# A change to a kernel

A Trainium2 kernel in raw Bass. Each change is traced through the code before it is run; then its result is given, and at the end why.

## The inputs

From the reference program:

~~~python
D_MODEL = 2048
BATCH = 1
SEQ = 512
DEPTH = 1
GRID_W = 64
CTX_LEN = 256
HEAD_DIM = 128
A_Q_HEADS = 6
A_KV_HEADS = 2
B_Q_HEADS = 6
B_KV_HEADS = 2
CONV_CH = D_MODEL - (A_Q_HEADS + B_Q_HEADS) * HEAD_DIM
CONV_WIDTH = 3
WINDOW = 128
Q_BLOCK = 128
ROPE_BASE = 10000.0
ROPE_PAIRS = HEAD_DIM // 4
NORM_EPS = 1e-6
NEG_INF = -1e30
ATTN_SCALE = HEAD_DIM ** -0.5
FFN_HIDDEN = ((8 * D_MODEL + 3 * 256 - 1) // (3 * 256)) * 256
KV_W_A = A_KV_HEADS * HEAD_DIM
KV_W_B = B_KV_HEADS * HEAD_DIM
OFF_AK = 0
OFF_AV = OFF_AK + KV_W_A
OFF_BK = OFF_AV + KV_W_A
OFF_BV = OFF_BK + KV_W_B
KV_COLS = OFF_BV + KV_W_B
OFF_AQ = KV_COLS
OFF_BQ = OFF_AQ + A_Q_HEADS * HEAD_DIM
OFF_CONV = OFF_BQ + B_Q_HEADS * HEAD_DIM
IN_COLS = OFF_CONV + 3 * CONV_CH
N_MOD = 6
kernel_name = "hybrid_parallel_groups_dit_block"
_drawn_inputs = setup_inputs
def setup_inputs(seed: int = 0) -> dict:
    key = jax.random.key(seed)
    ks = jax.random.split(key, 20)
    f32 = jnp.float32
    D, F, L = D_MODEL, FFN_HIDDEN, DEPTH
    def nrm(k, shape, scale):
        return jax.random.normal(k, shape, f32) * scale
    return {
        "x": nrm(ks[0], (BATCH, SEQ, D), 1.0),
        "c": nrm(ks[1], (BATCH, D), 1.0),
        "ctx": nrm(ks[2], (BATCH, CTX_LEN, D), 1.0),
        "c_ctx": nrm(ks[3], (D,), 1.0),
        "w_ada": nrm(ks[4], (L, D, N_MOD * D), D ** -0.5),
        "b_ada": nrm(ks[5], (L, N_MOD * D), 0.01),
        "g_mix_pre": 1.0 + nrm(ks[6], (L, D), 0.02),
        "g_mix_post": 1.0 + nrm(ks[7], (L, D), 0.02),
        "g_ffn_pre": 1.0 + nrm(ks[8], (L, D), 0.02),
        "g_ffn_post": 1.0 + nrm(ks[9], (L, D), 0.02),
        "w_in": nrm(ks[10], (L, D, IN_COLS), D ** -0.5),
        "q_norm": 1.0 + nrm(ks[11], (L, HEAD_DIM), 0.02),
        "k_norm": 1.0 + nrm(ks[12], (L, HEAD_DIM), 0.02),
        "sink": nrm(ks[13], (L, B_Q_HEADS), 1.0),
        "conv_w": nrm(ks[14], (L, CONV_WIDTH, CONV_CH), CONV_WIDTH ** -0.5),
        "w_out": nrm(ks[15], (L, D, D), D ** -0.5),
        "w_gate": nrm(ks[16], (L, D, F), D ** -0.5),
        "w_up": nrm(ks[17], (L, D, F), D ** -0.5),
        "w_down": nrm(ks[18], (L, F, D), F ** -0.5),
    }
def setup_inputs(seed=0):
    import zlib
    import numpy as np
    out = dict(_drawn_inputs(seed))
    spreads = {}
    factors = {'b_ada': 3.278,
     'g_mix_pre': 3.392,
     'g_mix_post': 4.75,
     'g_ffn_pre': 4.723,
     'g_ffn_post': 58.927,
     'q_norm': 35.022,
     'k_norm': 102.883,
     'sink': 8.0}
    for name, (base, spread) in spreads.items():
        noise = np.random.default_rng([zlib.crc32(name.encode()), seed]).standard_normal(out[name].shape)
        drawn = base * np.exp(spread * noise) if base else spread * noise
        out[name] = __import__('jax').numpy.asarray(drawn.astype(out[name].dtype))
    for name, factor in factors.items():
        out[name] = (out[name] * factor).astype(out[name].dtype)
    return out
~~~

## The kernel

This version passes the check below. Parts that the changes do not touch are left out, as marked.

~~~python
from contextlib import ExitStack
import concourse.bass as bass
from concourse import mybir
ALU = mybir.AluOpType
ACT = mybir.ActivationFunctionType
AX = mybir.AxisListType
F32 = mybir.dt.float32
F32R = mybir.dt.float32r
P = 128
D = 2048
KC = D // P
SEQ = 512
CTX = 256
TOK = SEQ + CTX
# ... lines 15 to 22 left out
UCOLS = 256
UCH = 4
UNIT = UCH * UCOLS
RING = 4
ADA0_UNITS = 64
KV_JOBS = 4
CONV_JOBS = 6
Q_JOBS = 6
IN_JOBS = KV_JOBS + CONV_JOBS + Q_JOBS
# ... lines 32 to 38 stand in the diff
U_C = U_IN + 4 * KV_JOBS
U_Q = U_C + 4 * CONV_JOBS
# ... lines 41 to 51 stand in the diff
BASE = 16512
R_H = BASE
R_C = R_H + 65536
R_QKV = R_C + 32768
R_STAGE = R_QKV + 49152
R_WHI = R_STAGE + 16384
# ... lines 58 to 67 stand in the diff
    v = u - FIRST
    return v % 2, first_fills(v % 2) + v // 2 + 1
def ada_steps(u):
    if u < U_C:
        return (1, 1, 2)[(u - U_IN - RING) % 3]
# ... lines 73 to 77 left out
def ffn_fills(slot):
    return first_fills(slot) + ((U_FFN - FIRST) // 2 if slot < 2 else 0)
def key_window(i):
    h, n = divmod(i, NQB)
# ... lines 82 to 85 left out
def hybrid_block(nc, a, out):
    ctx = ExitStack()
    def sb(name, shape, at, dt=F32):
        return nc.alloc_sbuf_tensor_at(name, shape, dt, offset=at)
    def sem(name):
        return ctx.enter_context(nc.semaphore(name))
    with ctx:
        PS = ctx.enter_context(nc.psum_tensor("PS", [P, 8, 512], F32))
        psf = PS[:, :, :].rearrange("p b n -> p (b n)")
# ... lines 95 to 101 stand in the diff
        fsum = sb("fsum", [P, SEQ], R_H + 4096)
        otok = sb("otok", [P, NQB, D], R_H + 32768)
        chi = sb("chi", [P, KC, CTX], R_C, F32R)
        clo = sb("clo", [P, KC, CTX], R_C + 16384, F32R)
        qraw = sb("qraw", [P, 2, SEQ], R_C)
        qsq = sb("qsq", [P, 2, SEQ], R_C + 4096)
        qsw = sb("qsw", [P, 2, SEQ], R_C + 8192)
        gpre = sb("gpre", [P, 4, SEQ], R_C + 12288)
        gpost = sb("gpost", [P, 4, SEQ], R_C)
        zpad = sb("zpad", [P, 4, SEQ + 2], R_C + 20480)
# ... lines 112 to 117 stand in the diff
        vv = sb("vv", [P, 6, 512], R_QKV + 36864)
        ktmp = sb("ktmp", [P, 8, TOK], R_QKV)
        xtok2 = sb("xtok2", [P, NQB, D], R_QKV)
        grow = sb("grow", [P, D], R_QKV + 32768)
        h2t = sb("h2t", [P, 3, SEQ], R_QKV + 32768)
        diag = sb("diag", [P, KC, P], R_QKV + 40960)
        facc = sb("facc", [P, KC, SEQ], R_QKV)
        hidhi = sb("hidhi", [P, 4, SEQ], R_QKV + 32768, F32R)
        hidlo = sb("hidlo", [P, 4, SEQ], R_QKV + 40960, F32R)
        stage = sb("stage", [P, RING, UNIT], R_STAGE)
        early = [sb(f"early{n}", [P, UNIT], R_C + o) for n, o in enumerate((8192, 12288, 24576, 28672))]
        whi = sb("whi", [P, RING, UNIT], R_WHI, F32R)
        wlo = sb("wlo", [P, RING, UNIT], R_WLO, F32R)
# ... lines 131 to 141 left out
        ident = small("ident", [P, P])
        ones = small("ones", [P, P])
        prob.append(sb("prob2", [P, TOK], at[0]))
# ... lines 145 to 151 left out
        silp = small("silp", [P, 64 + 124], F32R)
# ... lines 153 to 156 left out
        gain = small("gain", [P, 5, KC])
        xss = small("xss", [P, 4, 6])
# ... lines 159 to 161 left out
        ysq = small("ysq", [P, UCOLS])
# ... lines 163 to 176 left out
        v_ada = a["w_ada"].rearrange("(k p) n -> p k n", p=P)
        v_in = a["w_in"].rearrange("(k p) n -> p k n", p=P)
# ... lines 179 to 184 left out
        first_in = sem("first_in")
        const_in = sem("const_in")
        mask_in = sem("mask_in")
# ... lines 188 to 193 stand in the diff
        cols_ready = sem("cols_ready")
        silu_ready = sem("silu_ready")
        silp_ready = sem("silp_ready")
        hi_ready = sem("hi_ready")
        lo_ready = sem("lo_ready")
        unit_used = sem("unit_used")
        rms = sem("rms")
        xsq = sem("xsq")
        xhat = sem("xhat")
        x_turned = sem("x_turned")
        x_kept = sem("x_kept")
        row_kept = sem("row_kept")
        row_turned = sem("row_turned")
# ... lines 207 to 212 stand in the diff
        ada_kept = sem("ada_kept")
        mod_add = sem("mod_add")
        bank_act = sem("bank_act")
# ... lines 216 to 267 left out
        def first_slot(u):
            n = u % FIRST_RING
            return stage[:, n, :] if n < RING else early[n - RING][:, :]
        @block.sync
        def _(sp):
            def w_load(slot, src):
                sp.dma_start(stage[:, slot, :].rearrange("p (k n) -> p k n", k=UCH), src).then_inc(stage_in[slot], 16)
# ... lines 275 to 290 stand in the diff
                with sp.Fori(start, end) as j:
                    for q in range(4):
                        sp.wait_ge(lo_ready, U_IN - 1 + q + 4 * (job - start) + 4 * j)
                        w_load(q % 2, v_in[:, 4 * q:4 * q + 4, bass.ds(j * UCOLS, UCOLS)])
            with sp.Fori(0, OUT_JOBS) as j:
                for q in range(4):
                    k = UCH * OUT_ORDER[q]
                    src = v_out[:, k:k + UCH, bass.ds(j * UCOLS, UCOLS)]
                    sp.wait_ge(lo_ready, U_OUT - 1 + q + 4 * j)
                    w_load(q % 2, src)
            sp.wait_ge(lo_ready, U_FFN)
            sp.wait_ge(ada_used, 128)
            def ffn_loads(g):
                r = 0
                for pair in range(2):
                    for w in (v_gate, v_up):
                        for q in range(4):
                            sp.wait_ge(lo_ready, U_FFN - 3 + r + GROUP_UNITS * g)
                            w_load(r % RING, w[:, 4 * q:4 * q + 4, bass.ds(512 * g + UCOLS * pair, UCOLS)])
                            r += 1
                for d in range(8):
                    sp.wait_ge(lo_ready, U_FFN - 3 + r + GROUP_UNITS * g)
                    w_load(r % RING, v_down[:, bass.ds(4 * g, 4), UCOLS * d:UCOLS * d + UCOLS])
                    r += 1
            with sp.Fori(0, GROUPS) as g:
                ffn_loads(g)
            for t in range(NQB):
                sp.wait_ge(o_made, 2 * t + 2)
                sp.dma_start(o_tok[:, t, :], otok[:, t, :]).then_inc(stored, 16)
            sp.wait_ge(stored, 16 * NQB)
        @block.gpsimd
        def _(pool):
            nc.gpsimd.memset(ones[:], 1.0).then_inc(setup, 1)
            nc.gpsimd.memset(silp[:, :].bitcast(F32), 0.0).then_inc(setup, 1)
            ld = lambda dst, src: pool.dma_start(dst, src).then_inc(const_in, 16)
# ... lines 326 to 334 left out
                    ld(d[:, :, h, :], w[:, :, 1 - h, :])
            ld(cosT[:], a["rope_cos"])
            ld(sinT[:], a["rope_sin"])
# ... lines 338 to 344 stand in the diff
                pool.dma_start(stage[:, 2 + k % 2, :], v_ada[:, k, 4096:5120]).then_inc(ada_in[k % 2], 16)
            with pool.Fori(1, 8) as b:
                for k in range(KC):
                    pool.wait_ge(ada_used, k - 1 + 16 * b)
                    pool.dma_start(stage[:, 2 + k % 2, :], v_ada[:, k, bass.ds(4096 + 1024 * b, 1024)])\
# ... lines 350 to 353 left out
        def _(act):
            def copy_(dst, src):
                return nc.scalar.activation(dst, src, ACT.Copy)
            def split_hi(u, slot, count):
                act.wait_ge(stage_in[slot], 16 * count)
                act.wait_ge(unit_used, u - RING + 1)
                copy_(whi[:, u % RING, :], stage[:, slot, :]).then_inc(hi_ready, 1)
            def sqrt_(use, dst, src):
                act.wait_ge(rms, RSQRT_STEPS * use + 1)
                nc.scalar.activation(dst, src, ACT.Sqrt).then_inc(rms, 1)
            ld = lambda dst, src: act.dma_start(dst, src).then_inc(first_in, 16)
            ld(rows[96:112, 0, :], a["c"].rearrange("o (r n) -> (o r) n", n=P))
            ld(rows[112:128, 0, :], a["c_ctx"].rearrange("(r n) -> r n", n=P))
            ld(rows[0:96, 0, :], a["b_ada"].rearrange("(r n) -> r n", n=P))
            ld(ident[:], a["ident"])
            for t in range(6):
                src = a["x"][P * t:P * t + P, :] if t < 4 else a["ctx"][P * (t - 4):P * (t - 4) + P, :]
                act.dma_start(xtok[:, t, :], src).then_inc(x_in[t], 16)
# ... lines 372 to 380 stand in the diff
            def keep_x(g):
                c, t = divmod(g, 6)
                act.wait_ge(x_turned, g + 1)
                copy_(xT[:, 4 * c:4 * c + 4, P * t:P * t + P],
                      PS[:, 4 + g % 2, :].rearrange("p (c n) -> p c n", c=4)).then_inc(x_kept, 1)
            def h_upper(j):
                act.wait_ge(h_t, 2 * j + 1)
                copy_(hhi[:, j, :], xT[:, j, 0:SEQ]).then_inc(h_hi, 1)
                act.wait_ge(h_t, 2 * j + 2)
                copy_(chi[:, j, :], xT[:, j, SEQ:TOK]).then_inc(h_hi, 1)
            for u in range(FIRST):
                act.wait_ge(stage_in[u % FIRST_RING], 16 * (u // FIRST_RING + 1))
                if u >= RING:
                    act.wait_ge(unit_used, u - RING + 1)
                copy_(whi[:, u % RING, :], first_slot(u)).then_inc(hi_ready, 1)
                if 4 <= u < 16 and u % 2 == 0:
                    t = (u - 4) // 2
                    act.wait_ge(x_in[t], 16)
                    if t:
                        act.wait_ge(xsq, t)
                    nc.scalar.activation(junk[:], xtok[:, t, :], ACT.Square, accum_out=xss[:, 0, t:t + 1])\
                        .then_inc(xsq, 1)
                if u == X_TURN - 4:
                    sqrt_(0, xss[:, 2, :], xss[:, 1, :])
                if X_TURN + 3 <= u < X_TURN + 27:
                    keep_x(u - X_TURN - 3)
                if u in (19, 35, 51):
                    keep_row((u - 19) // 16)
# ... lines 409 to 417 stand in the diff
                for s in range(4):
                    act.dma_start(dst[32 * (s ^ 1):32 * (s ^ 1) + 32], src[32 * s:32 * s + 32]).then_inc(done, 16)
            def k_job(b):
                act.wait_ge(unit_used, U_IN + 8 * b + 4)
# ... lines 422 to 428 stand in the diff
                swap(ktmp[:, 7, 0:SEQ], ktmp[:, 0, 0:SEQ], kswap)
                if b == 0:
                    nc.scalar.activation(ktmp[:, 2, :], ktmp[:, 0, :], ACT.Square).then_inc(ksq, 1)
# ... lines 432 to 437 left out
            def v_job(b):
                act.wait_ge(unit_used, U_IN + 8 * b + 8)
                for t in (0, 4):
                    copy_(vv[:, t:t + 2, UCOLS * b:UCOLS * b + UCOLS],
                          PS[:, 3 + t // 2, :].rearrange("p (t n) -> p t n", t=2)).then_inc(bank_act, 1)
            def conv_job(j):
                act.wait_ge(unit_used, U_C + 4 * j + 4)
                if j == 4:
                    act.wait_ge(zdone, 2)
                for s in range(2):
                    c = 2 * (j % 2) + s
                    dst = (gpre[:, c, :], gpost[:, c, :], zpad[:, c, 1:SEQ + 1])[j // 2]
                    copy_(dst, PS[:, 2 * (j % 3) + s, :]).then_inc(bank_act, 1)
            def q_job(j):
                act.wait_ge(unit_used, U_Q + 4 * j + 4)
# ... lines 453 to 457 left out
                for s in range(2):
                    copy_(qraw[:, s, :], PS[:, 2 * (j % 3) + s, :]).then_inc(bank_act, 1)
# ... lines 460 to 466 left out
            for u in range(U_IN + 4, U_OUT + 4):
                e = u - 3
                if e == U_IN + 4:
                    k_job(0)
                if e == U_IN + 6:
                    sqrt_(1, ktmp[:, 5, :], ktmp[:, 4, :])
                if e == U_IN + 7:
                    k_swap_second(0)
                if e == U_IN + 8:
                    v_job(0)
                    sqrt_(2, ktmp[:, 5, :], ktmp[:, 4, :])
                if e == U_IN + 12:
                    k_job(1)
                if e == U_IN + 14:
                    k_swap_second(1)
                if e == U_IN + 16:
# ... lines 483 to 493 left out
            def exp_item(i):
# ... lines 495 to 503 left out
                nc.scalar.activation(prob[i % 3][:, 512 - w:TOK], psf[:, s0 + 512 - w:s0 + TOK], ACT.Exp,
# ... lines 505 to 508 left out
            def keep_pt(i):
                h, n = divmod(i, NQB)
# ... lines 511 to 516 left out
                if i == ADA_ITEM + KC - LAG:
                    copy_(adac[:], PS[:, 5, CTX:CTX + 8]).then_inc(ada_kept, 1)
                kept = pt[:, h % 2, :, P * n:P * n + P]
                turned = psf[:, 2048:2048 + TOK].rearrange("p (k n) -> p k n", n=P)
                if w == SEQ:
                    copy_(kept, turned).then_inc(pt_kept, 1)
                else:
                    copy_(kept[:, lo // P:(lo + w) // P], turned[:, lo // P:(lo + w) // P])
                    copy_(kept[:, 4:6], turned[:, 4:6]).then_inc(pt_kept, 1)
            def keep_conv_hi(c):
                act.wait_ge(conv_y, c + 1)
                copy_(hhi[:, 12 + c, :], gpre[:, c, :]).then_inc(o_hi, 1)
            def keep_o_hi(h):
                act.wait_ge(o_done, h + 1)
                copy_(hhi[:, h, :], PS[:, 6 + h % 2, :]).then_inc(o_hi, 1)
# ... lines 532 to 545 left out
            def y_squares(j):
                for t in range(NQB):
# ... lines 548 to 550 left out
                    nc.scalar.activation(ysq[:], ytok[:, t, UCOLS * j:UCOLS * j + UCOLS], ACT.Square,
                                         accum_out=yss[:, t, j:j + 1]).then_inc(y_sq, 1)
            def keep_gate_row(c):
                act.wait_ge(g_row, c + 1)
                copy_(grow[:, 512 * c:512 * c + 512], PS[:, 6 + c % 2, :]).then_inc(g_kept, 1)
            for u in range(U_OUT + 4, U_FFN + 4):
                e = u - 3
                if u < U_FFN:
                    split_hi(u, *slot_in(u))
                else:
                    act.wait_ge(stage_in[u - U_FFN], 16 * (ffn_fills(u - U_FFN) + 1))
                    act.wait_ge(unit_used, e)
                    copy_(whi[:, u % RING, :], stage[:, u - U_FFN, :]).then_inc(hi_ready, 1)
                if e in (U_OUT + 3, U_OUT + 4):
                    keep_gate_row(2 * (e - U_OUT - 3))
                    keep_gate_row(2 * (e - U_OUT - 3) + 1)
                if (e - U_OUT) % 4 == 0:
                    y_squares((e - U_OUT) // 4 - 1)
            sqrt_(4, tss[:, 0, 2, :], tss[:, 0, 1, :])
# ... lines 570 to 576 left out
            for j in range(KC):
# ... lines 578 to 583 left out
                copy_(hhi[:, j, :], h2t[:, j % 3, :]).then_inc(h2_hi, 1)
            def squares(d):
                act.wait_ge(unit_used, U_END - 8)
# ... lines 587 to 594 left out
            def keep_f(c):
                act.wait_ge(f_turned, c + 1)
                for t in range(2):
                    copy_(facc_tok[:, c, t, :], PS[:, 4 + t, :]).then_inc(f_kept_act, 1)
            def ffn(g, last):
                for r in range(GROUP_UNITS):
                    def silu(half):
                        act.wait_ge(unit_used, U_FFN + 1 + r + GROUP_UNITS * g)
# ... lines 603 to 605 left out
                    def upper(half):
                        for s in range(2):
                            act.wait_ge(hid_done, 4 * g + 2 * half + s + 1)
                            copy_(hidhi[:, 2 * half + s, :], sg[:, s, :]).then_inc(hid_hi, 1)
# ... lines 610 to 617 left out
                    if not (last and r >= GROUP_UNITS - RING):
                        act.wait_ge(stage_in[r % RING], 16 * (ffn_fills(r % RING) + r // RING + 2) + 96 * g)
                        act.wait_ge(unit_used, U_FFN + 1 + r + GROUP_UNITS * g)
                        copy_(whi[:, r % RING, :], stage[:, r % RING, :]).then_inc(hi_ready, 1)
# ... lines 622 to 626 left out
        def _(dve):
# ... lines 628 to 630 left out
                ins.then_inc(dchain, 1)
                return own[0]
            def link(ins):
                dve.wait_ge(dchain, mark(ins))
            def split_lo(u, slot):
                dve.wait_ge(hi_ready, u + 1)
                nc.vector.tensor_tensor(wlo[:, u % RING, :], stage[:, slot, :], whi[:, u % RING, :].bitcast(F32),
                                        ALU.subtract).then_inc(lo_ready, 1)
            def rsqrt_head(use, dst, sums, n):
                nc.vector.tensor_scalar(dst, sums, 1.0 / n, EPS, ALU.mult, ALU.add).then_inc(rms, 1)
            def rsqrt_tail(use, mean, root, tmp):
                n = RSQRT_STEPS * use + 2
                steps = (
# ... lines 644 to 659 left out
            parts = silp[:, 0:64].rearrange("p (k v) -> p k v", v=4)
            nc.vector.tensor_copy(parts[:, :, 0:2], silv).then_inc(silp_ready, 1)
            dve.wait_ge(silp_ready, 1)
            nc.vector.tensor_tensor(parts[:, :, 2:4], silv, parts[:, :, 0:2].bitcast(F32), ALU.subtract)\
                .then_inc(silp_ready, 1)
            def split_first(u):
                dve.wait_ge(hi_ready, u + 1)
                nc.vector.tensor_tensor(wlo[:, u % RING, :], first_slot(u), whi[:, u % RING, :].bitcast(F32),
                                        ALU.subtract).then_inc(lo_ready, 1)
            def first_mods(f):
                sums = PS[:, 6, 0:128].rearrange("p (k f c v) -> p k f c v", k=2, f=2, v=4)[:, :, f]
                m = msum[:, :, :].rearrange("p (k f c) v -> p k f c v", k=2, f=2)[:, :, f]
                part = lambda t: t.rearrange("p (k f c) -> p k f c", k=2, f=2)[:, :, f]
                dve.wait_ge(row_turned, 2 * f + 2)
# ... lines 674 to 683 left out
            def h_full(j):
                dve.wait_ge(x_kept, 6 * (j // 4) + 6)
                dve.wait_ge(mods, 4 * (j // 8) + 4)
                nc.vector.tensor_scalar(xT[:, j, 0:SEQ], xT[:, j, 0:SEQ], gain[:, 0, j:j + 1], modc[:, j:j + 1],
                                        ALU.mult, ALU.add).then_inc(h_t, 1)
                nc.vector.tensor_scalar(xT[:, j, SEQ:TOK], xT[:, j, SEQ:TOK], gain[:, 1, j:j + 1],
                                        modx[:, j:j + 1], ALU.mult, ALU.add).then_inc(h_t, 1)
            def h_lower(j):
                dve.wait_ge(h_hi, 2 * j + 1)
                nc.vector.tensor_tensor(hlo[:, j, :], xT[:, j, 0:SEQ], hhi[:, j, :].bitcast(F32), ALU.subtract)\
                    .then_inc(h_lo, 1)
                dve.wait_ge(h_hi, 2 * j + 2)
                nc.vector.tensor_tensor(clo[:, j, :], xT[:, j, SEQ:TOK], chi[:, j, :].bitcast(F32), ALU.subtract)\
                    .then_inc(h_lo, 1)
            for u in range(FIRST):
                split_first(u)
                if u == X_TURN:
                    dve.wait_ge(rows_turned, 2)
                    nc.vector.tensor_copy(colB[:], PS[:, 7, 128:208]).then_inc(cols_ready, 1)
                    dve.wait_ge(cols_ready, 2)
                if u == X_TURN - 5:
                    dve.wait_ge(xsq, 6)
# ... lines 706 to 720 stand in the diff
            split_lo(FIRST, 0)
            split_lo(FIRST + 1, 1)
            for j in range(8, KC):
                if j + 2 < KC:
                    h_full(j + 2)
                h_lower(j)
            seen = [0]
            def ada_step():
                n = seen[0]
                b, k = divmod(n, KC)
                seen[0] += 1
                w = stage[:, 2 + n % 2, :]
# ... lines 733 to 746 left out
            def k_job(b):
                dve.wait_ge(unit_used, U_IN + 8 * b + 4)
                nc.vector.tensor_copy(ktmp[:, 1, 0:SEQ], PS[:, 1, :]).then_inc(bank_dve, 1)
            def k_mean(s):
                dve.wait_ge(kstat, s + 1)
                rsqrt_head(1 + s, ktmp[:, 4, :], psf[:, 3072:3072 + TOK], P)
            def k_finish(b, s):
# ... lines 754 to 756 left out
                if b == 0:
# ... lines 758 to 762 left out
                    link(nc.vector.tensor_scalar(t[:, SEQ:TOK], raw[:, SEQ:TOK], kg, None, ALU.mult))
                    link(nc.vector.tensor_tensor(t[:, 0:SEQ], t[:, 0:SEQ], part, ALU.add))
                    nc.vector.tensor_tensor(res, t, ktmp[:, 5, :], ALU.mult).then_inc(kdone, 1)
                else:
# ... lines 767 to 769 left out
                    link(nc.vector.tensor_copy(res[:, SEQ:TOK], raw[:, SEQ:TOK]))
                    nc.vector.tensor_tensor(res[:, 0:SEQ], res[:, 0:SEQ], part, ALU.add).then_inc(kdone, 1)
            def v_job(b):
                dve.wait_ge(unit_used, U_IN + 8 * b + 8)
                nc.vector.tensor_copy(vv[:, 2:4, UCOLS * b:UCOLS * b + UCOLS],
# ... lines 775 to 801 left out
            for u in range(U_IN + 4, U_OUT + 4):
                e = u - 3
                if e == U_IN + 4:
                    k_job(0)
                if e == U_IN + 6:
                    k_mean(0)
                if e == U_IN + 7:
                    k_finish(0, 0)
                    k_mean(1)
                if e == U_IN + 8:
                    v_job(0)
                if e == U_IN + 9:
                    k_finish(0, 1)
                if e == U_IN + 12:
                    k_job(1)
                if e == U_IN + 14:
                    k_finish(1, 0)
                if e == U_IN + 15:
                    k_finish(1, 1)
                if e == U_IN + 16:
                    v_job(1)
                if e == U_C:
                    dve.wait_ge(unit_used, U_C)
# ... lines 825 to 900 left out
            def keep_conv_lo(c):
                dve.wait_ge(o_hi, c + 1)
                dve.wait_ge(conv_y, c + 1)
                nc.vector.tensor_tensor(hlo[:, 12 + c, :], gpre[:, c, :], hhi[:, 12 + c, :].bitcast(F32),
                                        ALU.subtract).then_inc(o_lo, 1)
# ... lines 906 to 930 left out
            def y_job(j):
                dve.wait_ge(unit_used, U_OUT + 4 * j + 4)
# ... lines 933 to 936 left out
            def y_gate(j):
                dve.wait_ge(y_sq, NQB * j + NQB)
                dve.wait_ge(g_kept, j // 2 + 1)
                y = ytok[:, :, UCOLS * j:UCOLS * j + UCOLS]
                g = grow[:, UCOLS * j:UCOLS * j + UCOLS].unsqueeze(1).broadcast_to([P, NQB, UCOLS])
                nc.vector.tensor_tensor(y, y, g, ALU.mult).then_inc(y_gated, 1)
            gate_diag()
            for u in range(U_OUT + 4, U_FFN + 4):
# ... lines 945 to 953 left out
                split_lo(u, slot_in(u)[0] if u < U_FFN else u - U_FFN)
# ... lines 955 to 970 left out
            for t in range(NQB):
                nc.vector.tensor_scalar(diag[:, t, :], ident[:], tss[:, 1, 2, t:t + 1], None, ALU.mult)\
                    .then_inc(x1_diag, 1)
            for j in range(KC):
                dve.wait_ge(h2_hi, j + 1)
                nc.vector.tensor_tensor(hlo[:, j, :], h2t[:, j % 3, :], hhi[:, j, :].bitcast(F32), ALU.subtract)\
# ... lines 977 to 992 left out
            def ffn(g, last):
                for r in range(GROUP_UNITS):
                    if r in (7, 15):
                        half = r // 8
                        dve.wait_ge(unit_used, U_FFN + 1 + r + GROUP_UNITS * g)
# ... lines 998 to 1001 left out
                        for s in range(2):
                            dve.wait_ge(hid_hi, 4 * g + 2 * half + s + 1)
                            nc.vector.tensor_tensor(hidlo[:, 2 * half + s, :], sg[:, s, :],
                                                    hidhi[:, 2 * half + s, :].bitcast(F32), ALU.subtract)\
                                .then_inc(hid_lo, 1)
                    if r >= 16:
                        d = r - 16
                        dve.wait_ge(unit_used, U_FFN + 1 + r + GROUP_UNITS * g)
# ... lines 1010 to 1017 left out
                    if not (last and r >= GROUP_UNITS - RING):
                        dve.wait_ge(hi_ready, U_FFN + RING + 1 + r + GROUP_UNITS * g)
                        nc.vector.tensor_tensor(wlo[:, r % RING, :], stage[:, r % RING, :],
                                                whi[:, r % RING, :].bitcast(F32), ALU.subtract).then_inc(lo_ready, 1)
# ... lines 1022 to 1041 left out
        def _(pe):
            mm = nc.tensor.matmul
            def three(dst, w, x, start, stop):
                (w_hi, w_lo), (x_hi, x_lo) = w, x
                mm(dst, w_hi, x_hi, start=start, stop=False)
                mm(dst, w_hi, x_lo, start=False, stop=False)
                return mm(dst, w_lo, x_hi, start=False, stop=stop)
            def wt(slot, k, s):
                n = slot * UNIT + k * UCOLS + s * P
                return (whi[:, :, :].rearrange("p r n -> p (r n)")[:, n:n + P],
                        wlo[:, :, :].rearrange("p r n -> p (r n)")[:, n:n + P])
            pe.wait_ge(first_in, 16 * N_FIRST)
            nc.tensor.transpose(PS[:, 7, 0:128], rows[:, 0, :], ident[:]).then_inc(rows_turned, 1)
            def turn_rows(b):
                pe.wait_ge(row_kept, b + 1)
                if b == 2:
                    pe.wait_ge(mods, 2)
                for q in range(8):
                    n = 4 * (8 * ADA0_BLOCKS[b] + q)
                    last = nc.tensor.transpose(PS[:, 6, n:n + 4], row4[:, P * q:P * q + P], ident[0:4, 0:4])
                last.then_inc(row_turned, 1)
            def turn_x(g):
                c, t = divmod(g, 6)
                pe.wait_ge(xhat, t + 1)
                if g >= 2:
# ... lines 1067 to 1107 stand in the diff
                    nc.tensor.transpose(PS[:, 7, 128:208], rows[0:80, 1, :], ident[0:80, 0:80]).then_inc(rows_turned, 1)
                if X_TURN <= u < X_TURN + 24:
# ... lines 1110 to 1116 stand in the diff
                for q in range(8):
                    last = mm(PS[:, bank, col + q:col + q + 1], acc[:, P * q:P * q + P], ones[:, 0:1], start=True, stop=True)
                last.then_inc(ada_sum, 1)
            def k_sum(s):
# ... lines 1121 to 1123 left out
                mm(PS[:, 6, :], ones[:], ktmp[:, 2 + s, 0:SEQ], start=True, stop=True)
                mm(PS[:, 7, 0:CTX], ones[:], ktmp[:, 2 + s, SEQ:TOK], start=True, stop=True).then_inc(kstat, 1)
            def v_units(b):
                for q in range(4):
                    u = U_IN + 8 * b + 4 + q
                    pe.wait_ge(lo_ready, u + 1)
                    for i in range(UCH):
                        k = UCH * q + i
                        w = (whi[:, u % RING, UCOLS * i:UCOLS * i + UCOLS],
                             wlo[:, u % RING, UCOLS * i:UCOLS * i + UCOLS])
                        for t in range(6):
                            if t < 4:
                                x = (hhi[:, k, P * t:P * t + P], hlo[:, k, P * t:P * t + P])
                            else:
                                x = (chi[:, k, P * (t - 4):P * (t - 3)], clo[:, k, P * (t - 4):P * (t - 3)])
                            last = three(PS[:, 3 + t // 2, UCOLS * (t % 2):UCOLS * (t % 2) + UCOLS], x, w,
                                         k == 0 and t % 2 == 0, k == KC - 1 and t % 2 == 1)
                    last.then_inc(unit_used, 1)
# ... lines 1142 to 1144 left out
                        pe.wait_ge(rms, 2 * RSQRT_STEPS + 1)
                        ada_reduce(0)
            def banks_empty(n_act, n_dve):
# ... lines 1148 to 1158 stand in the diff
            def product(banks, slot, q, first, last_, x=(hhi, hlo), chunk_ready=None):
                for i in range(UCH):
                    k = UCH * q + i
                    if chunk_ready:
                        chunk_ready(k)
                    for s in range(2):
                        last = three(PS[:, banks + s, :], wt(slot, i, s), (x[0][:, k, :], x[1][:, k, :]),
                                     first and i == 0, last_ and i == UCH - 1)
                return last
            def q_sum(j):
                pe.wait_ge(qsq_made, 2 * j + 2)
                for s in range(2):
                    for n in range(NQB):
                        c = NQB * (2 * j + s) + n
                        last = mm(PS[:, 7, c:c + 1], qsq[:, s, P * n:P * n + P], ones[:, 0:1], start=True, stop=True)
                last.then_inc(qsum, 1)
            def q_units(i3, sums):
                for r in range(3):
                    pe.wait_ge(bank_act, 4 + 2 * r + 6 * i3)
                    for q in range(4):
                        n = 4 * r + q
                        pe.wait_ge(lo_ready, U_C + 1 + n + 12 * i3)
                        product(2 * r, n % RING, q, q == 0, q == 3).then_inc(unit_used, 1)
# ... lines 1182 to 1191 left out
            def scores(i):
                h, n = divmod(i, NQB)
# ... lines 1194 to 1201 left out
                mm(psf[:, s0 + 512 - w:s0 + 512], qb, kT[:, kv, lo:lo + w], start=True, stop=True)
                mm(psf[:, s0 + 512:s0 + TOK], qb, kT[:, kv, SEQ:TOK], start=True, stop=True).then_inc(s_done, 1)
            def turn(i):
# ... lines 1205 to 1210 left out
                if i == ADA_ITEM + KC - LAG:
                    ada_reduce(5, 5, CTX)
                for k in range(w // P):
                    s = 512 - w + P * k
                    nc.tensor.transpose(psf[:, 2048 + lo + P * k:2048 + lo + P * k + P], prob[i % 3][:, s:s + P], ident[:])
                for k in range(2):
                    last = nc.tensor.transpose(PS[:, 5, P * k:P * k + P], prob[i % 3][:, 512 + P * k:640 + P * k], ident[:])
                last.then_inc(pt_turned, 1)
            def values(h, keys):
# ... lines 1220 to 1227 left out
                for k in keys:
                    every = h < A_HEADS or k >= 4
                    q0, q1 = (0, SEQ) if every else (P * max(k - 1, 0), P * min(k + 2, NQB))
                    last = mm(o[:, q0:q1], vv[:, k, P * kv:P * kv + P], pt[:, h % 2, k, q0:q1], start=(k == 4),
# ... lines 1232 to 1234 left out
            def out_unit(banks, q):
                k0 = UCH * OUT_ORDER[q]
                for i in range(UCH):
                    k = k0 + i
                    w = (whi[:, q, UCOLS * i:UCOLS * i + UCOLS], wlo[:, q, UCOLS * i:UCOLS * i + UCOLS])
                    for t in range(NQB):
                        o = (hhi[:, k, P * t:P * t + P], hlo[:, k, P * t:P * t + P])
                        last = three(PS[:, banks + t // 2, UCOLS * (t % 2):UCOLS * (t % 2) + UCOLS], o, w,
                                     (q, i, t % 2) == (0, 0, 0), (q, i, t % 2) == (3, UCH - 1, 1))
                last.then_inc(unit_used, 1)
            def first_out_unit(q, chunks):
                pe.wait_ge(lo_ready, U_OUT + 1 + q)
                pe.wait_ge(o_lo, chunks)
                out_unit(0, q)
            def gate_row(c):
# ... lines 1250 to 1252 left out
                for i in range(4):
                    last = mm(PS[:, 6 + c % 2, P * i:P * i + P], ones[:], diag[:, 4 * c + i, :], start=True, stop=True)
                last.then_inc(g_row, 1)
            for i in range(4 * HEADS + LAG):
                if i < 4 * HEADS:
                    scores(i)
                if i >= 6 and i % 4 != 1:
                    h, part = divmod(i - 6, 4)
# ... lines 1261 to 1276 left out
            with pe.Fori(0, 2) as i3:
                for r in range(3):
                    if r == 2:
                        pe.wait_ge(bank_dve, 4 + 2 + 6 * i3)
                    for q in range(4):
                        pe.wait_ge(lo_ready, U_OUT + 5 + 4 * r + q + 12 * i3)
# ... lines 1283 to 1285 left out
            for q in range(4):
                pe.wait_ge(lo_ready, U_FFN - 3 + q)
# ... lines 1288 to 1312 left out
            def ffn(g, first=False, last=False):
                r = 0
                for job in range(4):
# ... lines 1316 to 1322 left out
                    for q in range(4):
                        pe.wait_ge(lo_ready, U_FFN + 1 + r + GROUP_UNITS * g)
                        product(2 * (job % 2), r % RING, q, q == 0, q == 3, (hhi, hlo),
                                h2_chunk if first and job == 0 else None).then_inc(unit_used, 1)
                        r += 1
                for d in range(8):
# ... lines 1329 to 1332 left out
                    pe.wait_ge(lo_ready, U_FFN + 1 + r + GROUP_UNITS * g)
                    product(2 * (d % 2), r % RING, 0, True, True, (hidhi, hidlo),
                            (lambda i: pe.wait_ge(hid_lo, 1 + i + 4 * g)) if d == 0 else None).then_inc(unit_used, 1)
# ... lines 1336 to 1344 left out
            pe.wait_ge(f_sqsum, KC)
# ... lines 1346 to 1386 left out
~~~

## The check

Each version is built for the chip and then run in the instruction-level simulator with its race detector on. The run must end, and the outputs must be finite and agree with the reference within bounds. A version can fail by a data race, a semaphore race, a deadlock, NaN or inf, wrong values, a read of memory that it has not written, or a refusal by the build. The simulator fills memory that was never written with NaN and refuses most reads of bytes that still belong to an earlier tile.

## Change 1, to the kernel above

~~~diff
--- before.py
+++ after.py
@@ -32,7 +32,7 @@
 OUT_JOBS = 8
 GROUPS = FFN // (4 * P)
 GROUP_UNITS = 24
-U_IN = ADA0_UNITS
+U_IN = ADA0_UNITS - 2
 U_OUT = U_IN + 4 * IN_JOBS
 U_FFN = U_OUT + 4 * OUT_JOBS
 U_END = U_FFN + GROUPS * GROUP_UNITS
@@ -41,11 +41,12 @@
 RSQRT_STEPS = 7
 ADA0_BLOCKS = (0, 2, 1, 3)
 ADA0_BANK = (0, 2, 0, 4)
-EARLY_K = (54, 60)
-FIRST = ADA0_UNITS + len(EARLY_K)
+FIRST = ADA0_UNITS
 FIRST_RING = 8
 X_TURN = 22
 H_SPLIT = 48
+EARLY_LOAD = 40
+EARLY_PIECES = (54, 56, 58, 60, 62)
 ADA_ITEM = 4
 LAG = 2
 OUT_ORDER = (0, 3, 1, 2)
@@ -58,10 +59,6 @@
 R_WLO = R_WHI + 16384
 R_ACC = R_WLO + 16384
 R_SMALL = R_ACC + 4096
-def first_unit(u):
-    if u in EARLY_K:
-        return None, EARLY_K.index(u)
-    return divmod(u - sum(u > e for e in EARLY_K), KC)
 def first_fills(slot):
     return len(range(slot, FIRST, FIRST_RING))
 def slot_in(u):
@@ -95,7 +92,6 @@
         xtok = sb("xtok", [P, 6, D], R_H)
         junk = sb("junk", [P, D], R_H + 49152)
         row4 = sb("row4", [4, 1024], R_H + 57344)
-        xdiag = sb("xdiag", [P, 6, P], R_H + 61440)
         hhi = sb("hhi", [P, KC, SEQ], R_H, F32R)
         hlo = sb("hlo", [P, KC, SEQ], R_H + 32768, F32R)
         tsq = sb("tsq", [P, 2, SEQ], R_H)
@@ -112,6 +108,9 @@
         pt = sb("pt", [P, 2, 6, SEQ], R_C)
         prob = [sb(f"prob{n}", [P, TOK], R_C + 24576 + 3072 * n) for n in range(2)]
         ytok = sb("ytok", [P, NQB, D], R_C)
+        kstage = sb("kstage", [P, 2, UNIT], R_H + 49152)
+        khi = sb("khi", [P, 2, UNIT], R_H + 16384, F32R)
+        klo = sb("klo", [P, 2, UNIT], R_H + 24576, F32R)
         xT = sb("xT", [P, KC, TOK], R_QKV)
         qT = sb("qT", [P, HEADS, SEQ], R_QKV)
         kT = sb("kT", [P, 4, TOK], R_QKV + 24576)
@@ -188,6 +187,10 @@
         x_in = [sem(f"x_in{t}") for t in range(6)]
         x2_in = sem("x2_in")
         stage_in = [sem(f"stage_in{s}") for s in range(FIRST_RING)]
+        early_in = sem("early_in")
+        early_hi = sem("early_hi")
+        early_lo = sem("early_lo")
+        early_used = sem("early_used")
         ada_in = [sem(f"ada_in{s}") for s in range(2)]
         setup = sem("setup")
         rows_turned = sem("rows_turned")
@@ -207,6 +210,7 @@
         mods = sem("mods")
         h_t = sem("h_t")
         h_hi = sem("h_hi")
+        h_lo_pool = sem("h_lo_pool")
         h_lo = sem("h_lo")
         ada_used = sem("ada_used")
         ada_sum = sem("ada_sum")
@@ -275,16 +279,16 @@
             for u in range(FIRST):
                 if u >= FIRST_RING:
                     sp.wait_ge(lo_ready, u - FIRST_RING + 1)
-                b, k = first_unit(u)
-                if b is None:
-                    dst, src = (first_slot(u).rearrange("p (k n) -> p k n", k=UCH),
-                                v_in[:, UCH * k:UCH * k + UCH, 0:UCOLS])
-                else:
-                    n = 1024 * ADA0_BLOCKS[b]
-                    dst, src = first_slot(u), v_ada[:, k, n:n + 1024]
-                sp.dma_start(dst, src).then_inc(stage_in[u % FIRST_RING], 16)
+                b, k = divmod(u, KC)
+                n = 1024 * ADA0_BLOCKS[b]
+                sp.dma_start(first_slot(u), v_ada[:, k, n:n + 1024]).then_inc(stage_in[u % FIRST_RING], 16)
+                if u == EARLY_LOAD:
+                    sp.wait_ge(xsq, 6)
+                    for q in range(2):
+                        sp.dma_start(kstage[:, q, :].rearrange("p (k n) -> p k n", k=UCH),
+                                     v_in[:, UCH * q:UCH * q + UCH, 0:UCOLS]).then_inc(early_in, 16)
             for q in (2, 3):
-                sp.wait_ge(lo_ready, U_IN + q - 1)
+                sp.wait_ge(lo_ready, FIRST - FIRST_RING + q - 1)
                 w_load(q % 2, v_in[:, 4 * q:4 * q + 4, 0:UCOLS])
             for start, end, job in ((1, KV_JOBS, 1), (KV_JOBS + Q_JOBS, IN_JOBS, KV_JOBS),
                                     (KV_JOBS, KV_JOBS + Q_JOBS, KV_JOBS + CONV_JOBS)):
@@ -338,7 +342,14 @@
             ld(sinkc[:], a["sink"].rearrange("(o h) -> o h", o=1).broadcast_to([P, A_HEADS]))
             pool.dma_start(maskl[:], a["mask_left"]).then_inc(mask_in, 16)
             pool.dma_start(maskr[:], a["mask_right"]).then_inc(mask_in, 16)
-            pool.wait_ge(lo_ready, ADA0_UNITS)
+            for j in range(8):
+                pool.wait_ge(h_hi, 2 * j + 1)
+                nc.gpsimd.tensor_tensor(hlo[:, j, :], xT[:, j, 0:SEQ], hhi[:, j, :].bitcast(F32), ALU.subtract)\
+                    .then_inc(h_lo_pool, 1)
+                pool.wait_ge(h_hi, 2 * j + 2)
+                nc.gpsimd.tensor_tensor(clo[:, j, :], xT[:, j, SEQ:TOK], chi[:, j, :].bitcast(F32), ALU.subtract)\
+                    .then_inc(h_lo_pool, 1)
+            pool.wait_ge(lo_ready, FIRST - 4)
             for k in range(KC):
                 if k >= 2:
                     pool.wait_ge(ada_used, k - 1)
@@ -372,9 +383,8 @@
             act.wait_ge(cols_ready, 1)
             nc.scalar.activation(sil[:], cA, ACT.Silu).then_inc(silu_ready, 1)
             def keep_row(b):
-                last = [u for u in range(FIRST) if first_unit(u)[0] == b][-1]
                 n = 512 * ADA0_BANK[b]
-                act.wait_ge(unit_used, last + 1)
+                act.wait_ge(unit_used, KC * b + KC)
                 if b:
                     act.wait_ge(row_turned, b)
                 copy_(row4[:, :], psf[0:4, n:n + 1024]).then_inc(row_kept, 1)
@@ -409,9 +419,14 @@
                 if H_SPLIT <= u < H_SPLIT + 8:
                     act.wait_ge(x_turned, 24)
                     h_upper(u - H_SPLIT)
+                if u in (50, 52):
+                    act.wait_ge(early_in, 32)
+                    q = (u - 50) // 2
+                    copy_(khi[:, q, :], kstage[:, q, :]).then_inc(early_hi, 1)
             keep_row(3)
             for u in (FIRST, FIRST + 1):
                 split_hi(u, *slot_in(u))
+            act.wait_ge(early_used, 1)
             for j in range(8, KC):
                 h_upper(j)
             def swap(dst, src, done):
@@ -422,7 +437,7 @@
                 if b:
                     act.wait_ge(kdone, 2)
                 else:
-                    act.wait_ge(h_lo, 2 * KC)
+                    act.wait_ge(h_lo, 16)
                 copy_(ktmp[:, 0, 0:SEQ], PS[:, 0, :]).then_inc(bank_act, 1)
                 copy_(ktmp[:, 0:2, SEQ:TOK], PS[:, 2, :].rearrange("p (s n) -> p s n", s=2)).then_inc(bank_act, 1)
                 act.wait_ge(bank_act, 4 * b + 2)
@@ -706,15 +721,19 @@
                     rsqrt_head(0, xss[:, 1, :], xss[:, 0, :], D)
                 if u == X_TURN - 3:
                     rsqrt_tail(0, xss[:, 1, :], xss[:, 2, :], xss[:, 3, :])
-                    for t in range(6):
-                        nc.vector.tensor_scalar(xdiag[:, t, :], ident[:], xss[:, 2, t:t + 1], None, ALU.mult)\
-                            .then_inc(xhat, 1)
+                if X_TURN - 3 <= u < X_TURN + 3:
+                    t = u - X_TURN + 3
+                    nc.vector.tensor_scalar(xtok[:, t, :], xtok[:, t, :], xss[:, 2, t:t + 1], None, ALU.mult)\
+                        .then_inc(xhat, 1)
                 if u == 39:
                     first_mods(0)
                 if 40 <= u < 48:
                     h_full(u - 40)
-                if H_SPLIT <= u < H_SPLIT + 8:
-                    h_lower(u - H_SPLIT)
+                if u in (50, 52):
+                    q = (u - 50) // 2
+                    dve.wait_ge(early_hi, q + 1)
+                    nc.vector.tensor_tensor(klo[:, q, :], kstage[:, q, :], khi[:, q, :].bitcast(F32), ALU.subtract)\
+                        .then_inc(early_lo, 1)
             first_mods(1)
             h_full(8)
             h_full(9)
@@ -1067,41 +1086,52 @@
                     pe.wait_ge(x_kept, g - 1)
                 for i in range(4):
                     n = P * (4 * c + i)
-                    last = mm(PS[:, 4 + g % 2, P * i:P * i + P], xtok[:, t, n:n + P], xdiag[:, t, :],
-                              start=True, stop=True)
+                    last = nc.tensor.transpose(PS[:, 4 + g % 2, P * i:P * i + P], xtok[:, t, n:n + P], ident[:])
                 last.then_inc(x_turned, 1)
-            def k_unit(b, q, u, first):
+            def k_chunk(k, w, first):
+                if first and k < 8:
+                    pe.wait_ge(h_lo_pool, 2 * k + 2)
+                elif first:
+                    pe.wait_ge(h_lo, 2 * (k - 8) + 2)
+                for s in range(2):
+                    three(PS[:, s, :], w(s), (hhi[:, k, :], hlo[:, k, :]), k == 0, k == KC - 1)
+                    last = three(PS[:, 2, CTX * s:CTX * s + CTX], w(s), (chi[:, k, :], clo[:, k, :]),
+                                 (k, s) == (0, 0), (k, s) == (KC - 1, 1))
+                return last
+            def k_unit(b, q, first):
+                u = U_IN + 8 * b + q
                 pe.wait_ge(lo_ready, u + 1)
                 for i in range(UCH):
-                    k = UCH * q + i
-                    if first:
-                        pe.wait_ge(h_lo, 2 * k + 2)
-                    for s in range(2):
-                        w = wt(u % RING, i, s)
-                        three(PS[:, s, :], w, (hhi[:, k, :], hlo[:, k, :]), k == 0, k == KC - 1)
-                        last = three(PS[:, 2, CTX * s:CTX * s + CTX], w, (chi[:, k, :], clo[:, k, :]),
-                                     (k, s) == (0, 0), (k, s) == (KC - 1, 1))
+                    last = k_chunk(UCH * q + i, lambda s: wt(u % RING, i, s), first)
                 last.then_inc(unit_used, 1)
+            def early_chunk(k):
+                q, i = divmod(k, UCH)
+                if i == 0:
+                    pe.wait_ge(early_lo, q + 1)
+                    pe.wait_ge(row_kept, 3)
+                def w(s):
+                    n = UCOLS * i + P * s
+                    return khi[:, q, n:n + P], klo[:, q, n:n + P]
+                last = k_chunk(k, w, True)
+                if k == 7:
+                    last.then_inc(early_used, 1)
             pe.wait_ge(silp_ready, 2)
             for u in range(FIRST):
-                b, k = first_unit(u)
-                if b is None:
-                    pe.wait_ge(row_kept, 3)
-                    k_unit(0, k, u, True)
-                else:
-                    bank = ADA0_BANK[b]
-                    if (b, k) == (2, 0):
-                        pe.wait_ge(row_kept, 1)
-                    if (b, k) == (3, 0):
-                        pe.wait_ge(x_kept, 24)
-                    pe.wait_ge(lo_ready, u + 1)
-                    c4 = silp[:, 4 * k:4 * k + P]
-                    for s in range(2):
-                        mm(PS[:, bank + s, :], c4, whi[:, u % RING, 512 * s:512 * s + 512],
-                           start=(k == 0), stop=False)
-                        last = mm(PS[:, bank + s, :], c4, wlo[:, u % RING, 512 * s:512 * s + 512],
-                                  start=False, stop=(k == KC - 1))
-                    last.then_inc(unit_used, 1)
+                b, k = divmod(u, KC)
+                bank = ADA0_BANK[b]
+                if (b, k) == (2, 0):
+                    pe.wait_ge(row_kept, 1)
+                if (b, k) == (3, 0):
+                    pe.wait_ge(x_kept, 24)
+                pe.wait_ge(lo_ready, u + 1)
+                c4 = silp[:, 4 * k:4 * k + P]
+                for s in range(2):
+                    mm(PS[:, bank + s, :], c4, whi[:, u % RING, 512 * s:512 * s + 512], start=(k == 0), stop=False)
+                    last = mm(PS[:, bank + s, :], c4, wlo[:, u % RING, 512 * s:512 * s + 512],
+                              start=False, stop=(k == KC - 1))
+                last.then_inc(unit_used, 1)
+                if u in EARLY_PIECES:
+                    early_chunk(EARLY_PIECES.index(u))
                 if u == X_TURN - 2:
                     pe.wait_ge(const_in, 16 * N_CONST)
                     pe.wait_ge(cols_ready, 1)
@@ -1110,7 +1140,10 @@
                     turn_x(u - X_TURN)
                 if u in (21, 37, 53):
                     turn_rows((u - 21) // 16)
+            early_chunk(5)
             turn_rows(3)
+            early_chunk(6)
+            early_chunk(7)
             def ada_reduce(b, bank=6, col=0):
                 pe.wait_ge(ada_used, 16 * b + 16)
                 pe.wait_ge(mod_add, b)
@@ -1148,11 +1181,11 @@
                 pe.wait_ge(bank_act, n_act)
                 pe.wait_ge(bank_dve, n_dve)
             for q in (2, 3):
-                k_unit(0, q, U_IN + q, True)
+                k_unit(0, q, True)
             v_units(0)
             banks_empty(2, 1)
             for q in range(4):
-                k_unit(1, q, U_IN + 8 + q, False)
+                k_unit(1, q, False)
             banks_empty(4, 2)
             v_units(1)
             banks_empty(8, 4)
~~~

### Trace

1. Hunks in order.
- Constants: `U_IN = ADA0_UNITS - 2` goes from 64 to 62, and U_C, U_Q, U_OUT, U_FFN and U_END move with it. `FIRST` goes from 66 to 64. `EARLY_K` is dropped; EARLY_LOAD and EARLY_PIECES are new.
- `first_unit` and `xdiag` are removed.
- New buffers: `kstage` (R_H+49152), `khi` (R_H+16384), `klo` (R_H+24576).
- New semaphores: early_in, early_hi, early_lo, early_used, h_lo_pool.
- SP: plain ada loads, two kstage loads at u=40, new waits for q=2,3.
- Pool: hlo/clo for chunks 0..7; the lo_ready wait becomes FIRST-4.
- ACT: keep_row count, khi copies at u=50 and 52, early_used wait, h_lo wait of 16.
- DVE: in-place xtok scaling, klo; h_lower for 0..7 is gone.
- PE: turn_x becomes a transpose; k_chunk, early_chunk and k_unit use banks 0, 1, 2.

2. Is the new R_H overlay safe? A chunk of hhi or hlo is 2048 B. xtok spans 0..49152, junk 49152..57344, row4 57344..61440. kstage covers exactly junk. SP waits `xsq, 6`, so all six squares are complete. khi covers xtok t=2 and klo covers t=3; ACT passed `x_turned, 24` at u=48, before its khi copy at u=50, and klo follows through early_hi. hhi chunks 8..15 later overwrite khi and klo, but ACT waits `early_used, 1`, incremented by the last matmul of chunk 7. hlo 8..11 overwrite kstage from DVE. That comes behind h_hi, which ACT raises after its kstage reads and after its wait for early_used; PE raises early_used after waiting for both of DVE's klo subtractions (early_lo), so DVE's own kstage reads are covered too. Closed.

3. Is Pool's work legal and ordered? Both inputs and the output are in SBUF, elementwise, so the Trainium skill's ban on GpSimd access to PSUM does not apply. hlo 0..7 lies in 32768..49152 (xtok t=4,5), free after x_turned 24. Each core handles its own partitions of data that ACT and DVE wrote, behind h_hi. PE waits `h_lo_pool, 2k+2`. ktmp later reuses xT after unit_used 66, which PE reaches only after consuming all of Pool's chunks.

4. Do the PE waits cycle? After u=54 PE runs early_chunk(0), needing early_lo 1, row_kept 3 and h_lo_pool 2. ACT does khi at u=50 and keep_row(2) at u=51, which waits unit_used 48 and row_turned 2 (turned at u=37). Pool needs only h_hi from u=48 on. Banks 0/1 were freed by row_kept 3 and bank 2 by row_kept 2; block 3 uses banks 4/5. Chunk 7 follows turn_rows(3), whose keep_row(3) waits only unit_used 64 and row_turned 3. No cycle here.

5. Scaling in place: DVE writes xtok[t] at u=19+t with xhat+1, and PE transposes tile t at u=22+t after `xhat, t + 1`. The squares are done by xsq 6. This holds. The end of rsqrt_tail is left out.

6. Stage slots. Unit 56 is the last in slot 0. SP for q=2 waits 64-8+1=57, which is unit 56 split; q=3 waits 58. The next load (j=1, q=0) waits 62-1+4=65, meaning unit 64 is split. first_fills(0)=8, so unit 64 is fill 9: `v // 2 + 1` gives 9. For slots 2 and 3 Pool waits lo_ready 60, units 58 and 59 split. All agree. PE units 64 and 65 serve as k_unit q=2,3 with `u % RING` = 0, 1, and unit_used reaches 66 = U_IN+4. Counts agree.

7. Which whi/wlo slot does each later consumer use? Writers use `whi[:, u % RING, :]` and `wlo[:, u % RING, :]`. k_unit and v_units read by `u % RING`. But q_units reads `n % RING` for unit U_C+n, out_unit reads `whi[:, q, ...]` for unit U_OUT+q, and ffn reads `r % RING` for unit U_FFN+r. These are consistent only if U_C, U_OUT and U_FFN are multiples of 4. Before the change they were 80, 128, 160. Now they are 62+16=78, 62+64=126, 126+32=158, each 2 mod 4. Does anything in the diff realign them? No hunk touches q_units, out_unit, product's caller in ffn, or split_hi.

8. Run q_units: i3=0, r=0, q=0. PE waits `lo_ready, U_C + 1` = 79 and reads slot 0. Unit 78 went to slot 2. Slot 0 holds unit 76 (a V unit), or unit 80 once ACT writes it. By split_hi's gate, unit 80 may be written at `unit_used` ≥ 77, which PE passed before unit 78 started. Nothing would make the write of slot 0 wait for this read. The call of split_hi inside this ACT loop is in lines left out, so the printed output-projection loop is traced as well.

9. Output projection. For u in U_OUT+4..U_FFN-1, ACT runs the printed `split_hi(u, *slot_in(u))`. PE for unit 130 (r=0, q=0) waits `lo_ready, U_OUT + 5` = 131 and, with weights taken at `whi[:, q, ...]`, reads slot 0. Slot 0 was last filled by unit 128, and its next writer is unit 132, gated by `act.wait_ge(unit_used, 129)`. When PE works on unit 130 the count is already 130. So DVE's `wlo` write of unit 132 to slot 0, behind hi_ready, and PE's read of that slot have no order. A middle unit, 137 (q=3, slot 3), meets unit 139 in the same way, gated at 136. The gates protect the reader of `u % RING`, which is now two slots away.

10. FFN start: unit 158 goes to whi slot 2 from stage slot 0, while PE reads slot 0 for r=0, which may be receiving unit 160. Same fault, and on any schedule the weights belong to another unit.

11. Could something else stop the run first? The wait counts still agree by step 6, so slots do not alter progress; slots were all written long before, so there is no NaN from unwritten bytes; all shapes and dtypes stay legal. The wrong weights would give wrong values at the end, but the unordered accesses to whi and wlo come during the run, at the conv jobs or, on printed lines alone, at the output projection. The forecast is a data race on the weight ring between ACT/DVE writes and PE reads, with wrong values behind it.

Verdict before the run: it fails with a data race (chance of passing: 3 in 100).

### Result

The version failed with a data race.

~~~text
RaceCondition: Single-core race (core 0)
READ(whi_89) without proper synchronization with prior op WRITE(whi_89) which is Activation instruction #190, but this READ is only synchronized with Activation instructions through #189.
Prior Instruction I-1272 : ACT Activation wait:S[unit_used]>=78 out=[dt.float32r@whi_89_set+1024:[[4096, 128], [1, 1024]]] in=[dt.float32@stage_84_set+1024:[[4096, 128], [1, 1024]], 0, 1, 0] func=ActivationFunctionType.Copy  update:S[hi_ready]++1
Current Instruction I-6246 :  PE Matmult wait:S[lo_ready]>=R[PE_tmp_6243] out=[dt.float32@PS_set:[[4096, 128], [1, 512]]] in=[dt.float32r@hhi_52_set+2048:[[8192, 128], [1, 512]], dt.float32r@whi_89_set+1024:[[4096, 128], [1, 128]]] start_tensor_calc=False stop_tensor_calc=False tile_size=(128, 128) tile_position=(0, 0) 
~~~

## Trying a fix

Steps 7 and 8 found it. Activation #190, gated at `unit_used` 78, writes unit 81 to `whi_89_set+1024`, slot 1; PE reads slot 1 for unit 79. Taking slots as `(u - U_IN) % RING` from FIRST on restores agreement, since U_C, U_OUT and U_FFN remain multiples of four above U_IN.

~~~diff
--- before.py
+++ after.py
@@ -369,5 +369,5 @@
                 act.wait_ge(stage_in[slot], 16 * count)
                 act.wait_ge(unit_used, u - RING + 1)
-                copy_(whi[:, u % RING, :], stage[:, slot, :]).then_inc(hi_ready, 1)
+                copy_(whi[:, (u - U_IN) % RING, :], stage[:, slot, :]).then_inc(hi_ready, 1)
             def sqrt_(use, dst, src):
                 act.wait_ge(rms, RSQRT_STEPS * use + 1)
@@ -576,5 +576,5 @@
                     act.wait_ge(stage_in[u - U_FFN], 16 * (ffn_fills(u - U_FFN) + 1))
                     act.wait_ge(unit_used, e)
-                    copy_(whi[:, u % RING, :], stage[:, u - U_FFN, :]).then_inc(hi_ready, 1)
+                    copy_(whi[:, (u - U_IN) % RING, :], stage[:, u - U_FFN, :]).then_inc(hi_ready, 1)
                 if e in (U_OUT + 3, U_OUT + 4):
                     keep_gate_row(2 * (e - U_OUT - 3))
@@ -650,5 +650,6 @@
             def split_lo(u, slot):
                 dve.wait_ge(hi_ready, u + 1)
-                nc.vector.tensor_tensor(wlo[:, u % RING, :], stage[:, slot, :], whi[:, u % RING, :].bitcast(F32),
+                n = (u - U_IN) % RING
+                nc.vector.tensor_tensor(wlo[:, n, :], stage[:, slot, :], whi[:, n, :].bitcast(F32),
                                         ALU.subtract).then_inc(lo_ready, 1)
             def rsqrt_head(use, dst, sums, n):
@@ -1103,5 +1104,5 @@
                 pe.wait_ge(lo_ready, u + 1)
                 for i in range(UCH):
-                    last = k_chunk(UCH * q + i, lambda s: wt(u % RING, i, s), first)
+                    last = k_chunk(UCH * q + i, lambda s: wt((u - U_IN) % RING, i, s), first)
                 last.then_inc(unit_used, 1)
             def early_chunk(k):
@@ -1163,6 +1164,6 @@
                     for i in range(UCH):
                         k = UCH * q + i
-                        w = (whi[:, u % RING, UCOLS * i:UCOLS * i + UCOLS],
-                             wlo[:, u % RING, UCOLS * i:UCOLS * i + UCOLS])
+                        w = (whi[:, q, UCOLS * i:UCOLS * i + UCOLS],
+                             wlo[:, q, UCOLS * i:UCOLS * i + UCOLS])
                         for t in range(6):
                             if t < 4:
~~~

Writers and readers then agree from unit 64 on. The new risk is the seam: units 64 and 65 take slots 2 and 3, last held by 62 and 63, while their gates ask only 61 and 62. `keep_row(3)` already waits `unit_used` 64 on ACT, and DVE follows `hi_ready`. Units 66 and 67 replace 60 and 61. What remains is a left-out use of `u % RING` or an old count, which the race could have hidden. Chance of passing: 84 in 100.

The patched version passed the check.

The run confirms that writers and readers agree on a slot from unit 64 on; it was a simulator run, not a chip run. The patch cures the fault, adds no wait and keeps the early chunks and the new `U_IN`. That the conv loop calls `split_hi` rests on left-out lines, which the pass bears out. No hunk was tested alone. The printed code alone does not show that every use of the ring was mended, since parts of these phases are left out.

## Why change 1 failed

A slot may be rewritten only after its reader signals: that rule follows from the code's gates, and `u - RING + 1` protects the reader only if writer and reader compute the same slot. Before the change U_C, U_OUT and U_FFN were multiples of four, so both indices agreed. On a chip the fault would remain (not run): the Trainium skill's architecture page says engines synchronize only through semaphores, and in the conv, Q and output-projection phases the slot read never holds the unit meant anyway.

The trace in hindsight. The forecast was right. Step 7 decided it, and it holds for the phases from `U_C` up to the FFN. For the FFN it is too wide: inside `ffn` ACT and DVE also write slot `r % RING`, so only the first four units, written as `u % RING` before it, are misplaced. Step 8 traced the first unit of the conv phase and slot 0; the message shows the same fault one unit later, in slot 1. Step 8 missed that its own pair is ordered: `banks_empty(8, 4)` holds PE until the V job at `U_IN + 16` has raised its counts, which DVE does, and ACT by its matching left-out line, after writing unit 80. So unit 78 reads the weights of unit 80 without a race, while unit 81 is written after those counts and has no order with the read for unit 79.

Step 8 left the conv loop's call of `split_hi` open because it is not printed; the gate in the message fits that call. Steps 9 and 10 also name the output projection and the start of the FFN. Step 10 is wrong that slot 0 may still be receiving unit 160: ACT writes units 158 to 161 before it makes the `hhi` chunks that unit 158 reads, so the first FFN units would get wrong weights, not a race on these slots. No run shows a failure there, and in the patched version units 130 and 158 both map to slot 0, as their readers expect. The wrong weights that step 11 ranks second go with them.

To carry over. When a change shifts the unit number at which a phase starts, check its remainder by the ring size against every consumer that counts slots from the phase's own zero; matching semaphore counts do not show that the slots match.
